# A change to a kernel

A Trainium2 kernel in raw Bass for eight cores. Each change is traced through the code before it is run; then its result is given, and at the end why.

## The inputs

From the reference program:

~~~python
D_MODEL = 1024
BATCH = 8
SEQ = 2048
DEPTH = 4
DEC_BATCH = 128
DEC_SEQ = 8
PAST_LEN = 16384
PAGE_SIZE = 128
POOL_WINDOWS = (2, 4, 8, 16)
N_POOL_GROUPS = len(POOL_WINDOWS)
POOL_GROUP_DIM = D_MODEL // 8
WIDTH_A = N_POOL_GROUPS * POOL_GROUP_DIM
POOL_BUF = max(POOL_WINDOWS) - 1
CHUNK = 128
N_SGU_HEADS = 8
SGU_HEAD_DIM = D_MODEL // N_SGU_HEADS
WIDTH_B = N_SGU_HEADS * SGU_HEAD_DIM
D_FF = 4 * D_MODEL
D_IN = WIDTH_A + 2 * WIDTH_B + 2 * D_MODEL
EPS = 1e-6
kernel_name = "pool_sgu_gated_hybrid_step"
def setup_inputs(seed: int = 0) -> dict:
    key = jax.random.key(seed)
    ks = jax.random.split(key, 24)
    f32 = jnp.float32
    def nrm(k, shape, scale):
        return jax.random.normal(k, shape, f32) * scale
    return {
        "x_prompt": nrm(ks[0], (BATCH, SEQ, D_MODEL), 1.0),
        "x_sample": nrm(ks[1], (DEC_BATCH, DEC_SEQ, D_MODEL), 1.0),
        "state_pool": nrm(ks[2], (DEPTH, DEC_BATCH, POOL_BUF, WIDTH_A), 1.0),
        "w_in": nrm(ks[3], (DEPTH, D_MODEL, D_IN), D_MODEL ** -0.5),
        "w_pool_grp": nrm(ks[4], (DEPTH, N_POOL_GROUPS, POOL_GROUP_DIM, POOL_GROUP_DIM), POOL_GROUP_DIM ** -0.5),
        "pool_scale": 1.0 + nrm(ks[5], (DEPTH, WIDTH_A), 0.1),
        "w_spatial": nrm(ks[6], (DEPTH, N_SGU_HEADS, CHUNK, CHUNK), 0.1),
        "b_spatial": 1.0 + nrm(ks[7], (DEPTH, N_SGU_HEADS, CHUNK), 0.1),
        "ln_v_g": 1.0 + nrm(ks[8], (DEPTH, WIDTH_B), 0.05),
        "ln_v_b": nrm(ks[9], (DEPTH, WIDTH_B), 0.02),
        "w_branch_a": nrm(ks[10], (DEPTH, WIDTH_A, D_MODEL), WIDTH_A ** -0.5),
        "w_branch_b": nrm(ks[11], (DEPTH, WIDTH_B, D_MODEL), WIDTH_B ** -0.5),
        "w_out": nrm(ks[12], (DEPTH, D_MODEL, D_MODEL), D_MODEL ** -0.5),
        "w_up": nrm(ks[13], (DEPTH, D_MODEL, D_FF), D_MODEL ** -0.5),
        "w_down": nrm(ks[14], (DEPTH, D_FF, D_MODEL), D_FF ** -0.5),
        "g_pre_mix": 1.0 + nrm(ks[15], (DEPTH, D_MODEL), 0.05),
        "g_post_mix": 1.0 + nrm(ks[16], (DEPTH, D_MODEL), 0.05),
        "g_pre_ffn": 1.0 + nrm(ks[17], (DEPTH, D_MODEL), 0.05),
        "g_post_ffn": 1.0 + nrm(ks[18], (DEPTH, D_MODEL), 0.05),
    }
~~~

## The kernel

This version passes the check below. Parts that the changes do not touch are left out, as marked.

~~~python
import numpy as np
from collections import deque
from contextlib import ExitStack
import concourse.bass as bass
import concourse.mybir as mybir
from concourse.bass_utils import run_bass_kernel_spmd
F32 = mybir.dt.float32
BF16 = mybir.dt.bfloat16
I32 = mybir.dt.int32
AF = mybir.ActivationFunctionType
ALU = mybir.AluOpType
D = 1024
DIN = 4608
DFF = 4096
DEPTH = 4
NCORES = 8
SEQ = 2048
EPS = 1e-6
TMAX = 768
NTOK = SEQ + 128
BLOCKS = [(0, 768, False), (768, 768, False), (1536, 512, True)]
C_A, C_U, C_V, C_GA, C_GB = 0, 512, 1536, 2560, 3584
NSLOT = 4
SLOT_ELEMS = 4096
ROT_BANKS = [0, 1, 2, 3, 4, 5]
AUX_BANKS = [6, 7]
NRING = 24
NX = 6
GRAN = 32
NSG = 5
SAME_ENGINE_SYNC = True
class Sched:
# ... lines 33 to 39 left out
        self.lw = {}
# ... lines 41 to 48 left out
    def add_sem(self, key):
        name = "s_" + "_".join(str(k) for k in (key if isinstance(key, tuple) else (key,)))
        self.sems[key] = self.es.enter_context(self.nc.semaphore(name))
        self.val[key] = 0
    def op(self, eng, reads, writes, emit, semkey=None, inc=1, extra=()):
        e = self.eng[eng]
        own = semkey if semkey is not None else eng
        deps = {}
        def add(d):
            if d is None:
                return
            k, v = d
            if k == eng and (eng == "pe" or not SAME_ENGINE_SYNC):
                return
            if deps.get(k, 0) < v:
                deps[k] = v
        for r in reads:
            add(self.lw.get(r))
        for w in writes:
            add(self.lw.get(w))
            for k, v in self.rd.get(w, {}).items():
                add((k, v))
        for d in extra:
            add(d)
        for k, v in deps.items():
            if self.seen[eng].get(k, 0) >= v:
                continue
            e.wait_ge(self.sems[k], v)
            self.seen[eng][k] = v
        inst = emit(e)
        self.val[own] += inc
        inst.then_inc(self.sems[own], inc)
        tick = (own, self.val[own])
        for w in writes:
            self.lw[w] = tick
            self.rd[w] = {}
        for r in reads:
            d = self.rd.setdefault(r, {})
            if d.get(own, 0) < tick[1]:
                d[own] = tick[1]
        return tick
    def dma(self, reads, writes, out, in_):
        i = self.ring
        self.ring = (self.ring + 1) % NRING
        key = ("d", i)
        prev = (key, self.val[key])
        return self.op("sp", reads, writes, lambda e: e.dma_start(out=out, in_=in_), semkey=key, inc=16,
                       extra=(prev,) if prev[1] > 0 else ())
    def finish(self):
        e = self.eng["sp"]
        for i in range(NRING):
            key = ("d", i)
            if self.val[key] > 0:
                e.wait_ge(self.sems[key], self.val[key])
def build():
    nc = bass.Bass("TRN2", target_bir_lowering=False)
    def din(name, shape):
        return nc.dram_tensor(name, shape, F32, kind="ExternalInput").ap()
    def dout(name, shape):
        return nc.dram_tensor(name, shape, F32, kind="ExternalOutput").ap()
# ... lines 109 to 135 left out
    with es:
        S = Sched(nc, es)
        def sb(name, shape, dt):
            return es.enter_context(nc.sbuf_tensor(name, shape, dt))
        hT = sb("hT", [128, 8, NTOK], BF16)
        R = sb("R", [128, 32 * TMAX], BF16)
        oT = sb("oT", [128, 6, 1024], F32)
# ... lines 143 to 146 left out
        wslot = [sb(f"wslot{i}", [128, SLOT_ELEMS], BF16) for i in range(NSLOT)]
        AW = 896
        LD = 16
# ... lines 150 to 178 left out
        rr = sb("rr", [128, 8], F32)
        epsq = sb("epsq", [128, 8], F32)
        nra = sb("nra", [128, 8], F32)
        nry = sb("nry", [128, 8], F32)
        nrt = sb("nrt", [128, 8], F32)
# ... lines 184 to 188 left out
        ps = [es.enter_context(nc.psum_tensor(f"ps{i}", [128, 512], F32)) for i in range(8)]
        st = {"rot": 0, "aux": 0, "sg": 0, "x": 0, "slot": 0, "alt": 0, "sqj": 0, "htok": 0}
        def nxt(name, n):
            v = st[name]
            st[name] = (v + 1) % n
            return v
        def bank():
            return ROT_BANKS[nxt("rot", len(ROT_BANKS))]
        def aux():
            return AUX_BANKS[nxt("aux", len(AUX_BANKS))]
        def alt_eng():
            st["alt"] ^= 1
            return "act" if st["alt"] else "dve"
        def copy_op(eng, reads, writes, out, in_):
            if eng == "act":
                return S.op("act", reads, writes, lambda e: e.activation(out=out, in_=in_, func=AF.Copy))
            return S.op("dve", reads, writes, lambda e: e.tensor_copy(out=out, in_=in_))
        def span(lo, hi):
            return [("R", q) for q in range(lo // GRAN, (hi + GRAN - 1) // GRAN)]
        def chunk(base, c, t0, n):
            return span(base + c * TMAX + t0, base + c * TMAX + t0 + n)
        def chunks(base, cs, t0, n):
            return [k for c in cs for k in chunk(base, c, t0, n)]
        def b3row(i, f0=0, n=1024):
            return span(O_B3 + i * 1024 + f0, O_B3 + i * 1024 + f0 + n)
        def aek(g, lo, hi):
            return span(O_AE + 2 * (g * AW + lo), O_AE + 2 * (g * AW + hi))
        def hk(t0, n):
            return [("hT", t) for t in range(t0 // 128, (t0 + n) // 128)]
        xfree = deque(range(NX))
        def xslot():
            v = xfree.popleft()
            return v, xin[v], ("xin", v)
        def xdone(slot):
            xfree.append(slot[0])
        bgq = deque()
        pace = {"rate": 0.0, "acc": 0.0}
        def set_pace(total):
            pace["rate"] = len(bgq) / total
            pace["acc"] = 0.0
        def tick(weight):
            pace["acc"] += pace["rate"] * weight
            while bgq and pace["acc"] >= 1.0:
                pace["acc"] -= 1.0
                for f in bgq.popleft():
                    f()
        def bg_step():
            for f in bgq.popleft():
                f()
        def drain_bg():
            while bgq:
                for f in bgq.popleft():
                    f()
        class Steps:
            def __init__(self):
                self.at = {}
            def add(self, step, f):
                self.at.setdefault(step, []).append(f)
            def flush(self):
                if self.at:
                    bgq.extend(self.at.get(q, []) for q in range(max(self.at) + 1))
        slab_list = deque()
        sfree = deque(range(NSLOT))
        sready = deque()
        def pump(limit=NSLOT, extra=()):
            while sfree and slab_list and limit > 0:
                limit -= 1
                src_ap, kc, ncols = slab_list.popleft()
                s = sfree.popleft()
                dst = wslot[s][:, 0:kc * ncols].rearrange("p (k n) -> p k n", k=kc)
                S.op("pool", [], [("wslot", s)], lambda e, dst=dst, src_ap=src_ap: e.dma_start(out=dst, in_=src_ap),
                     semkey=("w", s), inc=16, extra=extra)
                sready.append((s, dst))
        def take():
            return sready.popleft()
        def release(slab):
            sfree.append(slab[0])
            pump()
        def wview(w2d, c0, ncols):
            return w2d.rearrange("(k p) n -> p k n", p=128)[:, :, c0:c0 + ncols]
        def lngcol(l, c):
            return pcB[:, l * 8 + c: l * 8 + c + 1]
        def pscol(l, g):
            return pcB[:, 32 + l * 4 + g: 32 + l * 4 + g + 1]
        def x_src(tile):
            return xs if tile == 16 else xp[128 * tile:128 * (tile + 1), :]
        def x_dst(tile):
            return ys if tile == 16 else yp[128 * tile:128 * (tile + 1), :]
        def proj_group(kc, lhs_fn, rhs_fn, reads, N, b=None, start=True, stop=True):
            if b is None:
                b = bank()
            def emit(e):
                last = None
                for k in range(kc):
                    last = e.matmul(ps[b][:, 0:N], lhsT=lhs_fn(k), rhs=rhs_fn(k), start=(start and k == 0),
                                    stop=(stop and k == kc - 1))
                return last
            S.op("pe", reads, [("ps", b)], emit)
            return b
        def load_rows(which, kind, l):
            S.dma([], [("grow", which)], grow[which][:], g_all[kind][l:l + 1, :].broadcast_to([128, 1024]))
        def evict_out(b, i, half, between=None):
            q = nxt("sqj", 2)
            S.op("act", [("ps", b)], [("sqj", q), ("ssh", half, i)],
                 lambda e: e.activation(out=sqj[q][:, 0:512], in_=ps[b][:, 0:512], func=AF.Square,
                                        accum_out=ssh[half][:, i:i + 1]))
            if between is not None:
                between()
            S.op("dve", [("ps", b), ("grow", 0)], [("oT", i, half), ("ps", b)],
                 lambda e: e.tensor_tensor(out=oT[:, i, half * 512:(half + 1) * 512], in0=ps[b][:, 0:512],
                                           in1=grow[0][:, half * 512:(half + 1) * 512], op=ALU.mult))
        def sum_halves(n):
            S.op("dve", [("ssh", h, i) for h in range(2) for i in range(n)], [("ssq", i) for i in range(n)],
                 lambda e: e.tensor_tensor(out=ssq[:, 0:n], in0=ssh[0][:, 0:n], in1=ssh[1][:, 0:n], op=ALU.add))
        def square_acc(i, dst, dkey):
            q = nxt("sqj", 2)
            S.op("act", [("oT", i, 0), ("oT", i, 1)], [("sqj", q), dkey],
                 lambda e: e.activation(out=sqj[q][:, :], in_=oT[:, i, :], func=AF.Square, accum_out=dst))
        def newton(n, akeys, emit_a, dst, dkey):
            S.op("dve", akeys, ["nra"], emit_a)
            ai, ti, yi = (t[:, 0:n].bitcast(I32) for t in (nra, nrt, nry))
            a, t, y = nra[:, 0:n], nrt[:, 0:n], nry[:, 0:n]
            S.op("dve", ["nra"], ["nrt"],
                 lambda e: e.tensor_scalar(out=ti, in0=ai, scalar1=1, scalar2=None, op0=ALU.logical_shift_right))
            S.op("dve", ["nrt"], ["nry"],
                 lambda e: e.tensor_scalar(out=yi, in0=ti, scalar1=-1.0, scalar2=float(0x5f3759df), op0=ALU.mult, op1=ALU.add))
            for it in range(3):
                S.op("dve", ["nry"], ["nrt"], lambda e: e.tensor_tensor(out=t, in0=y, in1=y, op=ALU.mult))
                S.op("dve", ["nrt", "nra"], ["nrt"],
                     lambda e: e.scalar_tensor_tensor(out=t, in0=t, scalar=-0.5, in1=a, op0=ALU.mult, op1=ALU.mult))
                out, okey = (dst, dkey) if it == 2 else (y, "nry")
                S.op("dve", ["nrt", "nry"], [okey],
                     lambda e, out=out: e.scalar_tensor_tensor(out=out, in0=t, scalar=1.5, in1=y, op0=ALU.add, op1=ALU.mult))
        def rsqrt(n, corr):
            keys = [("ssq", i) for i in range(n)]
            if corr:
                newton(n, keys + ["epsq"],
                       lambda e: e.scalar_tensor_tensor(out=nra[:, 0:n], in0=ssq[:, 0:n], scalar=1.0 / 1024.0,
                                                        in1=epsq[:, 0:n], op0=ALU.mult, op1=ALU.add), rr[:, 0:n], "rr")
            else:
                newton(n, keys,
                       lambda e: e.tensor_scalar(out=nra[:, 0:n], in0=ssq[:, 0:n], scalar1=1.0 / 1024.0, scalar2=EPS,
                                                 op0=ALU.mult, op1=ALU.add), rr[:, 0:n], "rr")
        def eps_term(tiles):
            n, t0 = len(tiles), tiles[0]
            S.op("dve", [("ms", t) for t in tiles], ["epsq"],
                 lambda e: e.tensor_scalar(out=epsq[:, 0:n], in0=ms[:, t0:t0 + n], scalar1=1.0 / 1024.0, scalar2=EPS,
                                           op0=ALU.mult, op1=ALU.add))
            S.op("dve", ["epsq"], ["epsq"],
                 lambda e: e.scalar_tensor_tensor(out=epsq[:, 0:n], in0=epsq[:, 0:n], scalar=EPS, in1=epsq[:, 0:n],
                                                  op0=ALU.mult, op1=ALU.mult))
        def make_h(i, norm, qh):
            okeys = [("oT", i, 0), ("oT", i, 1)]
            if norm:
                S.op("dve", okeys + ["rr", ("grow", 1)], [("htok", qh)],
                     lambda e: e.scalar_tensor_tensor(out=htok[qh][:, :], in0=oT[:, i, :], scalar=rr[:, i:i + 1],
                                                      in1=grow[1][:], op0=ALU.mult, op1=ALU.mult))
            else:
                S.op("dve", okeys + [("grow", 1)], [("htok", qh)],
                     lambda e: e.tensor_tensor(out=htok[qh][:, :], in0=oT[:, i, :], in1=grow[1][:], op=ALU.mult))
        def trans_h(tile, qh, eng="act"):
            b = aux()
            pv = ps[b][:, :].bitcast(BF16).rearrange("p (c t) -> p c t", c=8)
            def emit(e):
                last = None
                for c in range(8):
                    last = e.transpose(out=pv[:, c, :], in_=htok[qh][:, c * 128:(c + 1) * 128], identity=ident16[:])
                return last
            S.op("pe", [("htok", qh), "ident16"], [("ps", b)], emit)
            copy_op(eng, [("ps", b)], [("hT", tile)], hT[:, :, tile * 128:(tile + 1) * 128], pv)
        def h_steps(P, at, tiles, norm, pitch):
            for i, tile in enumerate(tiles):
                q = {}
                def mk(i=i, q=q):
                    q["q"] = nxt("htok", 2)
                    make_h(i, norm, q["q"])
                P.add(at + pitch * i, mk)
                P.add(at + pitch * i + pitch, lambda tile=tile, q=q: trans_h(tile, q["q"]))
            return at + pitch * (len(tiles) - 1) + 3
        def init_steps(tiles):
            P = Steps()
            n = len(tiles)
            for i, tile in enumerate(tiles):
                P.add(i, lambda i=i, tile=tile: S.dma([], [("oT", i, 0), ("oT", i, 1)], oT[:, i, :], x_src(tile)))
                P.add(i + 5, lambda i=i: square_acc(i, ssq[:, i:i + 1], ("ssq", i)))
            P.add(n + 7, lambda: rsqrt(n, False))
            h_steps(P, n + 8, tiles, True, 1)
            P.flush()
        def post(i, tile, slot):
            S.op("dve", [("oT", i, 0), ("oT", i, 1), "rr", slot[2]], [("oT", i, 0), ("oT", i, 1)],
                 lambda e: e.scalar_tensor_tensor(out=oT[:, i, :], in0=oT[:, i, :], scalar=rr[:, i:i + 1],
                                                  in1=slot[1][:], op0=ALU.mult, op1=ALU.add))
            S.dma([("oT", i, 0), ("oT", i, 1)], [("xd", tile)], x_dst(tile), oT[:, i, :])
            xdone(slot)
        def xload(tile, first_x):
            slot = xslot()
            S.dma([] if first_x else [("xd", tile)], [slot[2]], slot[1][:], x_src(tile) if first_x else x_dst(tile))
            return slot
        def boundary_steps(l, kind, tiles, more, pre):
            n = len(tiles)
            P = Steps()
            slots = {}
            first_x = l == 0 and kind == 0
            def ld(i):
                slots[i] = xload(tiles[i], first_x)
            def stat(i):
                if kind == 0:
                    square_acc(i, ms[:, tiles[i]:tiles[i] + 1], ("ms", tiles[i]))
                else:
                    square_acc(i, ssq[:, i:i + 1], ("ssq", i))
            def start():
                sum_halves(n)
                rsqrt(n, kind == 1)
            for i in range(min(pre, n)):
                ld(i)
            if more:
                P.add(0, lambda: load_rows(1, 2 if kind == 0 else 0, l if kind == 0 else l + 1))
            if kind == 1:
                P.add(0, lambda: eps_term(tiles))
            P.add(1, start)
            p = 4
            for i in range(n):
                if i >= pre:
                    P.add(p - 4 + 2 * i, lambda i=i: ld(i))
                P.add(p + 2 * i, lambda i=i: post(i, tiles[i], slots[i]))
                if more:
                    P.add(p + 3 + 2 * i, lambda i=i: stat(i))
            if more and kind == 0:
                h_steps(P, p + 1, tiles, False, 2)
            elif more:
                e = p + 3 + 2 * (n - 1)
                P.add(e + 2, lambda: rsqrt(n, False))
                h_steps(P, e + 4, tiles, True, 2)
            P.flush()
        def prep_steps(l):
            sl = {}
            def ld_wsp():
                sl["wsp"] = xslot()
                S.dma([], [sl["wsp"][2]], sl["wsp"][1][:].rearrange("p (h s) -> p h s", h=8), w_sp[l].rearrange("h t s -> t h s"))
                sl["bsb"] = xslot()
                S.dma([], [sl["bsb"][2]], sl["bsb"][1][:], b_sp[l:l + 1, :].broadcast_to([128, 1024]))
                sl["bb"] = xslot()
                S.dma([], [sl["bb"][2]], sl["bb"][1][:], ln_b[l:l + 1, :].broadcast_to([128, 1024]))
                sl["wpg"] = xslot()
                S.dma([], [sl["wpg"][2]], sl["wpg"][1][:, 0:512].rearrange("p (g d) -> p g d", g=4), w_pg[l].rearrange("g c d -> c g d"))
            def casts():
                S.op("dve", [sl["wpg"][2]], ["wpg"],
                     lambda e: e.tensor_copy(out=wpg[:].rearrange("p g d -> p (g d)"), in_=sl["wpg"][1][:, 0:512]))
                S.op("dve", [sl["bb"][2]], ["bb16"], lambda e: e.tensor_copy(out=bb16[:], in_=sl["bb"][1][:]))
                xdone(sl["wpg"])
                xdone(sl["bb"])
            def release_stage():
                xdone(sl["wsp"])
                xdone(sl["bsb"])
            def wm(h0):
                b = aux()
                def emit(e):
                    last = None
                    for hh in range(4):
                        last = e.transpose(out=ps[b][:, hh * 128:(hh + 1) * 128],
                                           in_=sl["wsp"][1][:, (h0 + hh) * 128:(h0 + hh + 1) * 128], identity=ident[:])
                    return last
                S.op("pe", [sl["wsp"][2], "ident"], [("ps", b)], emit)
                S.op("dve", [("ps", b), "trilT"], [("WmT", h0)],
                     lambda e: e.tensor_tensor(out=WmT[:, h0:h0 + 4, :], in0=ps[b][:, :].rearrange("p (a t) -> p a t", a=4),
                                               in1=trilT[:].unsqueeze(1).broadcast_to([128, 4, 128]), op=ALU.mult))
            def ws(h0):
                b = aux()
                def emit(e):
                    last = None
                    for hh in range(4):
                        last = e.matmul(ps[b][:, hh * 128:(hh + 1) * 128], lhsT=rep16[:, :],
                                        rhs=WmT[:, h0 + hh, 0:8].unsqueeze(1).broadcast_to([128, 16, 8]), start=True, stop=True)
                    return last
                S.op("pe", [("WmT", h0), "rep16"], [("ps", b)], emit)
                S.op("dve", [("ps", b), "bmask"], [("WsT", h0)],
                     lambda e: e.tensor_tensor(out=WsT[:, h0:h0 + 4, :], in0=ps[b][:, :].rearrange("p (a t) -> p a t", a=4),
                                               in1=bmask[:].unsqueeze(1).broadcast_to([128, 4, 128]), op=ALU.mult))
            def cc(h0, samp):
                b = aux()
                Wt, wkey = (WsT, "WsT") if samp else (WmT, "WmT")
                def emit(e):
                    last = None
                    for hh in range(4):
                        last = e.matmul(ps[b][:, hh * 128:(hh + 1) * 128], lhsT=bb16[:, (h0 + hh) * 128:(h0 + hh + 1) * 128],
                                        rhs=Wt[:, h0 + hh, :], start=True, stop=True)
                    return last
                S.op("pe", [(wkey, h0), "bb16"], [("ps", b)], emit)
# ... lines 477 to 488 left out
            P = Steps()
# ... lines 490 to 499 left out
            P.add(10 if l else 7, lambda: cc(4, False))
            P.add(11 if l else 8, lambda: cc(0, True))
            P.add(12 if l else 9, lambda: cc(4, True))
            P.add(12 if l else 9, release_stage)
            P.flush()
        blk_tiles = [list(range(0, 6)), list(range(6, 12)), list(range(12, 17))]
        stg_next = deque()
        def load_state(l):
            slot = xslot()
            view = slot[1][:, :].rearrange("p (a f) -> p a f", a=2)
            for hh in range(2):
                S.dma([], [slot[2]], view[0:120, hh, :], sp_in[l, hh * 120:(hh + 1) * 120, :])
            stg_next.append(slot)
        def mix_phase(l, bi, between=None):
            p0, npr, samp = BLOCKS[bi]
            T = npr + (128 if samp else 0)
            NT = T // 128
            subs = [(0, 384), (384, T - 384)]
            SBASE = LD + npr
            H = p0
            first = l == 0 and bi == 0
            W_A, W_V, W_U, W_GA, W_GB = 1.3, 0.15, 0.15, 0.7, 1.7
            set_pace(8 * W_A + 2 * NT * W_V + 16 * W_U + 16 * W_GA + 15 * W_GB)
            vs = xslot() if samp else None
            if samp:
# ... lines 525 to 527 left out
            def v_group(slab, half, i):
                slh, svh = slab
                issamp = samp and i == NT - 1
                b = proj_group(8, lambda k: hT[:, k, H + i * 128:H + (i + 1) * 128], lambda k: svh[:, k, :],
                               [("wslot", slh)] + hk(H + i * 128, 128), 512)
                if issamp:
                    S.op("act", [("ps", b)], [vs[2]],
                         lambda e: e.activation(out=vs[1][:, half * 512:(half + 1) * 512],
                                                in_=ps[b][:, 0:512], func=AF.Gelu_apprx_tanh))
                    S.op("dve", [vs[2]], [("vstats", i, half)],
                         lambda e: e.bn_stats(out=vstats[:, i, half, :], in_=vs[1][:, half * 512:(half + 1) * 512]))
                else:
                    S.op("act", [("ps", b)], b3row(i, half * 512, 512),
                         lambda e: e.activation(out=B3[:, i, half * 512:(half + 1) * 512], in_=ps[b][:, 0:512],
                                                func=AF.Gelu_apprx_tanh))
                    S.op("dve", b3row(i, half * 512, 512), [("vstats", i, half)],
                         lambda e: e.bn_stats(out=vstats[:, i, half, :], in_=B3[:, i, half * 512:(half + 1) * 512]))
            allae = [k for g in range(4) for k in aek(g, 0, LD)]
            if bi == 0:
                S.op("dve", [], allae, lambda e: e.memset(aext[:, :, 0:LD], 0.0))
            else:
                S.op("dve", ["atail"], allae, lambda e: e.tensor_copy(out=aext[:, :, 1:LD], in_=atail[:, :, :]))
            def samp_state():
                for hh in range(2):
                    b = aux()
                    def emit(e, b=b, hh=hh):
                        last = None
                        for g in range(4):
                            last = e.transpose(out=ps[b][:, g * 128:g * 128 + 120], in_=stg[0:120, hh, g * 128:(g + 1) * 128],
                                               identity=ident[0:120, 0:120])
                        return last
                    S.op("pe", [stk, "ident"], [("ps", b)], emit)
                    for g in range(4):
# ... lines 561 to 563 left out
                        copy_op("dve", [("ps", b)], aek(g, lo, lo + 8 * 23), dst, srcp)
                S.dma([], [("sps_old", l)], sps[l, :, 0:7, :],
                      sp_in[l].rearrange("(q r) f -> q r f", r=15)[:, 8:15, :])
            anw = xslot() if samp else None
# ... lines 568 to 594 left out
                    def emit(e, b=b):
                        last = None
                        for g in range(4):
                            last = e.transpose(out=ps[b][0:15, g * 128:(g + 1) * 128], in_=aext[:, g, npr + LD - 15:npr + LD],
                                               identity=ident[:])
                        return last
# ... lines 601 to 606 left out
                    def emit2(e, b=b):
                        last = None
                        for g in range(4):
                            last = e.transpose(out=ps[b][:, g * 128:(g + 1) * 128], in_=anw[1][:, g * 128:(g + 1) * 128],
                                               identity=ident[:])
                        return last
# ... lines 613 to 622 left out
                    def E(off, length):
                        return aext[:, g, LD + c0 + off: LD + c0 + off + length]
                    def Tm(t, off, length):
                        return t[:, 15 + off: 15 + off + length]
# ... lines 627 to 630 left out
                    def E(off, length):
                        return aext[:, g, SBASE:SBASE + 368].rearrange("p (q r) -> p q r", r=23)[
                            :, :, 15 + off:15 + off + length]
                    def Tm(t, off, length):
                        return t[:, 0:368].rearrange("p (q r) -> p q r", r=23)[:, :, 15 + off:15 + off + length]
# ... lines 636 to 670 left out
            def pooling(seg):
                out = []
                for (gA, gB) in ((3, 2), (1, 0)):
                    A = pool_chain(gA, seg, tmpA[0], tmpA[1], [("tmpA", 0), ("tmpA", 1)], t3, "t3")
                    Bc = pool_chain(gB, seg, tmpB[0], tmpB[1], [("tmpB", 0), ("tmpB", 1)], t3p, "t3p")
                    for i in range(max(len(A), len(Bc))):
                        if i < len(A):
                            out.append(A[i])
                        if i < len(Bc):
                            out.append(Bc[i])
                return out
            def u_group(slab, h, n, n0, N):
                sl, sv = slab
                hh = h % 4
                b = proj_group(8, lambda k: sv[:, k, hh * 128:(hh + 1) * 128], lambda k: hT[:, k, H + n0:H + n0 + N],
                               [("wslot", sl)] + hk(H + n0, N), N)
                S.op("act", [("ps", b)], chunk(O_B0, h, n0, N),
                     lambda e: e.activation(out=B0[:, h, n0:n0 + N], in_=ps[b][:, 0:N], func=AF.Gelu_apprx_tanh))
# ... lines 689 to 702 left out
            def samp_v():
                i = NT - 1
                S.op("act", [vs[2], "vrs", "vnm"], b3row(i),
                     lambda e: e.activation(out=B3[:, i, :], in_=vs[1][:, :], func=AF.Identity,
                                            scale=vrs[:, i:i + 1], bias=vnm[:, i:i + 1]))
            def samp_out():
                i = NT - 1
                S.op("act", [vs[2], "vrs", "vnm"], [vs[2]],
                     lambda e: e.activation(out=vs[1][:, :], in_=vs[1][:, :], func=AF.Identity,
                                            scale=vrs[:, i:i + 1], bias=vnm[:, i:i + 1]))
                rows = []
                for src in (ln_g, ln_b):
                    row = xslot()
                    S.dma([], [row[2]], row[1][:], src[l:l + 1, :].broadcast_to([128, 1024]))
                    rows.append(row)
                return rows
            def samp_out2(rows):
                for row, op in zip(rows, (ALU.mult, ALU.add)):
                    S.op("dve", [vs[2], row[2]], [vs[2]],
                         lambda e, row=row, op=op: e.tensor_tensor(out=vs[1][:, :], in0=vs[1][:, :], in1=row[1][:], op=op))
                    xdone(row)
                S.dma([vs[2]], [("svs", l)], svs[l], vs[1][:, :])
                xdone(vs)
# ... lines 726 to 740 left out
            def pool_ops(k):
                for _ in range(k):
                    if pq:
                        pq.popleft()()
            for half in range(2):
                slab = take()
                for i in range(NT):
                    v_group(slab, half, i)
                    pool_ops(3 if samp else 2)
                    if half == 0 and i == 2:
                        a_outputs()
                    if first:
# ... lines 753 to 758 left out
            def wpg_stage(n, n0, N):
                for g in (3, 2, 1, 0):
                    ck = chunk(O_DT, g, n0, N)
                    b = proj_group(1, lambda k: wpg[:, g, :], lambda k: dT[:, g, n0:n0 + N], ["wpg"] + ck, N)
                    S.op("act", [("ps", b), "pcB"], ck,
                         lambda e, b=b, g=g: e.activation(out=dT[:, g, n0:n0 + N], in_=ps[b][:, 0:N], func=AF.Copy,
                                                          scale=pscol(l, g)))
            if l == 0 and bi == 0:
                while not prep_done["v"]:
                    bg_step()
                set_pace(16 * W_U + 16 * W_GA + 15 * W_GB)
            def spatial(h, n, n0, N):
                tiles = list(range(n0 // 128, (n0 + N) // 128))
                b = bank()
                h4 = (h // 4) * 4
                def emit(e):
                    last = None
                    for ti, i in enumerate(tiles):
                        Wt = WsT if (samp and i == NT - 1) else WmT
                        last = e.matmul(ps[b][:, ti * 128:(ti + 1) * 128], lhsT=B3[:, i, h * 128:(h + 1) * 128],
                                        rhs=Wt[:, h, :], start=True, stop=True)
                    return last
                S.op("pe", [k for i in tiles for k in b3row(i, h * 128, 128)] + [("WmT", h4), ("WsT", h4)], [("ps", b)], emit)
                npt = len(tiles) - (1 if (samp and tiles[-1] == NT - 1) else 0)
                if npt > 0:
                    S.op("dve", [("ps", b), ("Cm", h4), "pcB"], [("ps", b)],
                         lambda e: e.scalar_tensor_tensor(
                             out=ps[b][:, 0:npt * 128].rearrange("p (a t) -> p a t", a=npt),
                             in0=ps[b][:, 0:npt * 128].rearrange("p (a t) -> p a t", a=npt),
                             scalar=lngcol(l, h), in1=Cm[:, h, :].unsqueeze(1).broadcast_to([128, npt, 128]),
                             op0=ALU.mult, op1=ALU.add))
                if npt < len(tiles):
                    S.op("dve", [("ps", b), ("Cs", h4), "pcB"], [("ps", b)],
                         lambda e: e.scalar_tensor_tensor(
                             out=ps[b][:, npt * 128:(npt + 1) * 128], in0=ps[b][:, npt * 128:(npt + 1) * 128],
                             scalar=lngcol(l, h), in1=Cs[:, h, :], op0=ALU.mult, op1=ALU.add))
                ck = chunk(O_B0, h, n0, N)
                S.op("dve", [("ps", b)] + ck, ck,
                     lambda e: e.tensor_tensor(out=B0[:, h, n0:n0 + N], in0=B0[:, h, n0:n0 + N],
                                               in1=ps[b][:, 0:N], op=ALU.mult))
            SLAG = 10
            for idx in range(16):
# ... lines 801 to 805 left out
                if idx % 8 == 7:
                    release(slab)
                if samp and idx == SLAG - 1:
                    samp_v()
                if idx in (9, 12):
# ... lines 811 to 816 left out
            def gate(idx, key):
# ... lines 818 to 823 left out
                b = proj_group(8, lambda k: sv[:, k, jj * 128:(jj + 1) * 128], lambda k: hT[:, k, H + n0:H + n0 + N],
                               [("wslot", sl)] + hk(H + n0, N), N)
                q = nxt("sg", NSG)
                sgq[key, idx] = q
                S.op("act", [("ps", b)], [("sg", q)],
                     lambda e: e.activation(out=sgring[q][:, 0:N], in_=ps[b][:, 0:N], func=AF.Sigmoid))
                if idx % 8 == 7:
                    release(gsl[key])
            def branch_a(idx):
# ... lines 833 to 838 left out
                b = proj_group(4, lambda k: sv[:, k, j * 128:(j + 1) * 128], lambda k: dT[:, k, n0:n0 + N],
                               [("wslot", sl)] + chunks(O_DT, range(4), n0, N), N)
                S.op("dve", [("ps", b), ("sg", q)], chunk(O_AE, j, n0, N),
                     lambda e: e.tensor_tensor(out=B2[:, j, n0:n0 + N], in0=ps[b][:, 0:N], in1=sgring[q][:, 0:N], op=ALU.mult))
                if idx == 15:
                    release(gsl["ba"])
            def branch_b(idx):
# ... lines 846 to 852 left out
                b = proj_group(8, lambda k: sv[:, k, jj * 128:(jj + 1) * 128], lambda k: B0[:, k, n0:n0 + N],
                               [("wslot", sl)] + chunks(O_B0, range(8), n0, N), N)
                S.op("dve", [("ps", b), ("sg", q)], [("ps", b)],
                     lambda e: e.tensor_tensor(out=ps[b][:, 0:N], in0=ps[b][:, 0:N], in1=sgring[q][:, 0:N], op=ALU.mult))
                ck = chunk(O_AE, j, n0, N)
                S.op("dve", [("ps", b)] + ck, ck,
# ... lines 859 to 862 left out
            for idx in range(18):
# ... lines 864 to 868 left out
                if idx >= 2:
                    branch_a(idx - 2)
                    tick(W_GA)
                if samp and idx == 2:
                    rows = samp_out()
            for idx in range(18):
                if idx < 16:
                    gate(idx, "b")
                if idx >= 2:
                    branch_b(idx - 2)
                    tick(W_GB)
                if samp and idx == 4:
                    samp_out2(rows)
            drain_bg()
            if bi == 1:
                load_state(l)
            for half in range(2):
                slab = take()
                sl, sv = slab
                for i in range(NT):
                    b = proj_group(8, lambda k: B2[:, k, i * 128:(i + 1) * 128], lambda k: sv[:, k, :],
                                   [("wslot", sl)] + chunks(O_AE, range(8), i * 128, 128), 512)
                    evict_out(b, i, half)
                release(slab)
        def ffn_phase(l, bi):
            p0, npr, samp = BLOCKS[bi]
            T = npr + (128 if samp else 0)
            NT = T // 128
            subs = [(0, 384), (384, T - 384)]
            H = p0
            final = l == DEPTH - 1 and bi == 2
            tiles = blk_tiles[bi]
            set_pace(64 + 3 * NT * 1.35 - 3)
            for s8 in range(8):
                slab = take()
                sl, sv = slab
                for jj in range(4):
                    j = s8 * 4 + jj
                    for n, (n0, N) in enumerate(subs):
                        b = proj_group(8, lambda k: sv[:, k, jj * 128:(jj + 1) * 128], lambda k: hT[:, k, H + n0:H + n0 + N],
                                       [("wslot", sl)] + hk(H + n0, N), N)
                        ck = chunk(0, j, n0, N)
                        S.op("act", [("ps", b)], ck,
                             lambda e: e.activation(out=fT[:, j, n0:n0 + N], in_=ps[b][:, 0:N], func=AF.Relu))
                        S.op("dve", ck, ck,
                             lambda e: e.tensor_tensor(out=fT[:, j, n0:n0 + N], in0=fT[:, j, n0:n0 + N],
                                                       in1=fT[:, j, n0:n0 + N], op=ALU.mult))
                        tick(1.0)
                release(slab)
                if s8 == 0:
                    load_rows(0, 3, l)
            xs_slots = {}
            def finish_scale(i):
                S.op("dve", [("ssh", 0, i), ("ssh", 1, i)], [("fs", i)],
                     lambda e: e.tensor_tensor(out=ssq[:, i:i + 1], in0=ssh[0][:, i:i + 1], in1=ssh[1][:, i:i + 1], op=ALU.add))
                S.op("dve", [("fs", i), "epsq"], [("fs", i)],
                     lambda e: e.scalar_tensor_tensor(out=rr[:, i:i + 1], in0=ssq[:, i:i + 1], scalar=1.0 / 1024.0,
                                                      in1=epsq[:, i:i + 1], op0=ALU.mult, op1=ALU.add))
                S.op("act", [("fs", i)], [("fs", i)],
                     lambda e: e.activation(out=rr[:, i:i + 1], in_=rr[:, i:i + 1], func=AF.Ln))
                S.op("act", [("fs", i)], [("fs", i), "rr"],
                     lambda e: e.activation(out=rr[:, i:i + 1], in_=rr[:, i:i + 1], func=AF.Exp, scale=-0.5))
            for half in range(2):
                banks = [bank() for _ in range(NT)]
                for ks in range(4):
                    slab = take()
                    sl, sv = slab
                    if half == 0 and ks == 3:
                        drain_bg()
                        if final:
                            eps_term(tiles)
                            for i in range(NT):
                                xs_slots[i] = xload(tiles[i], False)
                    for i in range(NT):
                        proj_group(8, lambda k: fT[:, ks * 8 + k, i * 128:(i + 1) * 128], lambda k: sv[:, k, :],
                                   [("wslot", sl)] + chunks(0, range(ks * 8, ks * 8 + 8), i * 128, 128), 512,
                                   b=banks[i], start=(ks == 0), stop=(ks == 3))
                        if half == 0 and ks < 3:
                            tick(1.35)
                        if ks == 3:
                            if final and half == 1:
                                evict_out(banks[i], i, half, lambda: finish_scale(i))
                                if i > 0:
                                    post(i - 1, tiles[i - 1], xs_slots[i - 1])
                            else:
                                evict_out(banks[i], i, half)
                    release(slab)
            if final:
                post(NT - 1, tiles[NT - 1], xs_slots[NT - 1])
        for l in range(DEPTH):
            w_in_l = w_in[l]
            for bi in range(3):
                for c0 in (C_A, C_V, C_V + 512, C_U, C_U + 512, C_GA):
                    slab_list.append((wview(w_in_l, c0, 512), 8, 512))
                slab_list.append((wview(w_ba[l], 0, 1024), 4, 1024))
                slab_list.append((wview(w_in_l, C_GA + 512, 512), 8, 512))
                for half in range(2):
                    slab_list.append((wview(w_in_l, C_GB + 512 * half, 512), 8, 512))
                    slab_list.append((wview(w_bb[l], 512 * half, 512), 8, 512))
                for half in range(2):
                    slab_list.append((wview(w_out[l], 512 * half, 512), 8, 512))
            for bi in range(3):
                for s8 in range(8):
                    slab_list.append((wview(w_up[l], 512 * s8, 512), 8, 512))
                for half in range(2):
                    for ks in range(4):
                        slab_list.append((wview(w_down[l, 1024 * ks:1024 * (ks + 1), :], 512 * half, 512), 8, 512))
        S.dma([], [("oT", 0, 0), ("oT", 0, 1)], oT[:, 0, :], x_src(0))
        S.dma([], ["ident"], ident[:], c_ident)
        load_rows(1, 0, 0)
        for i in range(1, 6):
            S.dma([], [("oT", i, 0), ("oT", i, 1)], oT[:, i, :], x_src(i))
        pump(1, (S.lw[("oT", 0, 0)],))
        pump(NSLOT, (S.lw[("oT", 5, 0)],))
        S.op("dve", ["ident"], ["ident16"], lambda e: e.tensor_copy(out=ident16[:], in_=ident[:]))
        def first_scale(i):
            square_acc(i, ssq[:, i:i + 1], ("ssq", i))
            S.op("act", [("ssq", i)], [("fs", i)], lambda e: e.activation(out=rr[:, i:i + 1], in_=ssq[:, i:i + 1], func=AF.Ln,
                                                                         bias=EPS, scale=1.0 / 1024.0))
            S.op("act", [("fs", i)], [("fs", i), "rr"],
                 lambda e: e.activation(out=rr[:, i:i + 1], in_=rr[:, i:i + 1], func=AF.Exp, scale=-0.5))
        def first_h(i):
            q = nxt("htok", 2)
            okeys = [("oT", i, 0), ("oT", i, 1)]
            S.op("dve", okeys + [("fs", i), ("grow", 1)], [("htok", q)],
                 lambda e: e.scalar_tensor_tensor(out=htok[q][:, :], in0=oT[:, i, :], scalar=rr[:, i:i + 1],
                                                  in1=grow[1][:], op0=ALU.mult, op1=ALU.mult))
            trans_h(i, q, "dve")
        for i in range(6):
            first_scale(i)
        for i in range(3):
            first_h(i)
        def second_part():
            for i in range(3, 6):
                first_h(i)
        S.dma([], ["trilT"], trilT[:], c_tril)
        S.dma([], ["bmask"], bmask[:], c_bmask)
        S.dma([], ["invcnt"], invcnt[:].rearrange("p g w -> p (g w)"), c_invcnt)
        rp_slot = xslot()
        _, rp, rpk = rp_slot
        S.dma([], [rpk], rp[:, 0:128], c_rep)
        S.op("dve", [rpk], ["rep16"], lambda e: e.tensor_copy(out=rep16[:], in_=rp[:, 0:128]))
        xdone(rp_slot)
        pst_slot = xslot()
        _, pst, pstk = pst_slot
        S.dma([], [pstk], pst[0:32, 0:128], ln_g.rearrange("l (c p) -> (l c) p", p=128))
        S.dma([], [pstk], pst[32:48, 0:128], pool_scale.rearrange("l (c p) -> (l c) p", p=128))
        prep_done = {"v": False}
        def pcb():
            b = aux()
            S.op("pe", [pstk, "ident"], [("ps", b)],
                 lambda e: e.transpose(out=ps[b][:, 0:48], in_=pst[0:48, 0:128], identity=ident[0:48, 0:48]))
            S.op("dve", [("ps", b)], ["pcB"], lambda e: e.tensor_copy(out=pcB[:], in_=ps[b][:, 0:48]))
            xdone(pst_slot)
        def mark():
            prep_done["v"] = True
        bgq.append([pcb])
        prep_steps(0)
        bgq.append([mark])
        init_steps(blk_tiles[1])
        init_steps(blk_tiles[2])
        for l in range(DEPTH):
            for bi in range(3):
                mix_phase(l, bi, second_part if l == 0 and bi == 0 else None)
                boundary_steps(l, 0, blk_tiles[bi], True, 2 if bi == 1 else 5)
            for bi in range(3):
                if bi == 0 and l + 1 < DEPTH:
                    prep_steps(l + 1)
                ffn_phase(l, bi)
                if l < DEPTH - 1 or bi < 2:
                    boundary_steps(l, 1, blk_tiles[bi], l < DEPTH - 1, 5)
        drain_bg()
        S.finish()
    return nc
_CONSTS = None
def _consts():
    global _CONSTS
    if _CONSTS is None:
        ident = np.eye(128, dtype=np.float32)
        s = np.arange(128)
        tril = (s[:, None] <= s[None, :]).astype(np.float32)
        bmask = ((s[:, None] // 8) == (s[None, :] // 8)).astype(np.float32)
        rep = np.zeros((128, 128), np.float32)
        rep[s % 8, s] = 1.0
        inv = np.zeros((4, 15), np.float32)
        for g, w in enumerate((2, 4, 8, 16)):
            for pos in range(15):
                inv[g, pos] = 1.0 / min(w, pos + 1)
        invcnt = np.ascontiguousarray(np.broadcast_to(inv.reshape(1, 60), (128, 60)))
        _CONSTS = dict(c_ident=ident, c_tril=tril, c_bmask=bmask, c_rep=rep, c_invcnt=invcnt)
    return _CONSTS
_NC = None
def kernel(x_prompt, x_sample, state_pool, w_in, w_pool_grp, pool_scale, w_spatial, b_spatial,
           ln_v_g, ln_v_b, w_branch_a, w_branch_b, w_out, w_up, w_down,
           g_pre_mix, g_post_mix, g_pre_ffn, g_post_ffn):
    global _NC
    f = lambda a: np.ascontiguousarray(np.asarray(a, dtype=np.float32))
    if _NC is None:
        _NC = build()
    nc = _NC
    x_prompt = f(x_prompt); x_sample = f(x_sample); state_pool = f(state_pool)
    shared = dict(w_in=f(w_in), w_pg=f(w_pool_grp), pool_scale=f(pool_scale), w_sp=f(w_spatial),
                  b_sp=f(b_spatial).reshape(DEPTH, 1024), ln_g=f(ln_v_g), ln_b=f(ln_v_b), w_ba=f(w_branch_a),
                  w_bb=f(w_branch_b), w_out=f(w_out), w_up=f(w_up), w_down=f(w_down), g_pre_mix=f(g_pre_mix),
                  g_post_mix=f(g_post_mix), g_pre_ffn=f(g_pre_ffn), g_post_ffn=f(g_post_ffn))
    shared.update(_consts())
    in_maps = []
    for c in range(NCORES):
        m = dict(shared)
        m["xp"] = x_prompt[c]
        m["xs"] = np.ascontiguousarray(x_sample[16 * c:16 * (c + 1)].reshape(128, D))
        m["sp"] = np.ascontiguousarray(state_pool[:, 16 * c:16 * (c + 1)].reshape(DEPTH, 240, 512))
        in_maps.append(m)
    res = run_bass_kernel_spmd(nc, in_maps, core_ids=list(range(NCORES)))
    r = res.results
    y_prompt = np.stack([r[c]["yp"] for c in range(NCORES)], axis=0)
# ... lines 1085 to 1091 left out
~~~

## The check

Each version is built for the chip and then run in the instruction-level simulator with its race detector on. The run must end, and the outputs must be finite and agree with the reference within bounds. A version can fail by a data race, a semaphore race, a deadlock, NaN or inf, wrong values, a read of memory that it has not written, or a refusal by the build. The simulator fills memory that was never written with NaN and refuses most reads of bytes that still belong to an earlier tile.

## Change 1, to the kernel above

~~~diff
--- before.py
+++ after.py
@@ -372,7 +372,7 @@
                 P.add(i, lambda i=i, tile=tile: S.dma([], [("oT", i, 0), ("oT", i, 1)], oT[:, i, :], x_src(tile)))
                 P.add(i + 5, lambda i=i: square_acc(i, ssq[:, i:i + 1], ("ssq", i)))
             P.add(n + 7, lambda: rsqrt(n, False))
-            h_steps(P, n + 8, tiles, True, 1)
+            h_steps(P, n + 8, tiles, True, 2)
             P.flush()
         def post(i, tile, slot):
             S.op("dve", [("oT", i, 0), ("oT", i, 1), "rr", slot[2]], [("oT", i, 0), ("oT", i, 1)],
@@ -924,10 +924,31 @@
                 S.op("dve", [("fs", i), "epsq"], [("fs", i)],
                      lambda e: e.scalar_tensor_tensor(out=rr[:, i:i + 1], in0=ssq[:, i:i + 1], scalar=1.0 / 1024.0,
                                                       in1=epsq[:, i:i + 1], op0=ALU.mult, op1=ALU.add))
+            def finish_tile(i):
+                slot = xs_slots[i]
                 S.op("act", [("fs", i)], [("fs", i)],
                      lambda e: e.activation(out=rr[:, i:i + 1], in_=rr[:, i:i + 1], func=AF.Ln))
-                S.op("act", [("fs", i)], [("fs", i), "rr"],
+                S.op("act", [("fs", i)], [("fs", i)],
                      lambda e: e.activation(out=rr[:, i:i + 1], in_=rr[:, i:i + 1], func=AF.Exp, scale=-0.5))
+                for half in range(2):
+                    c0 = half * 512
+                    ok = ("oT", i, half)
+                    if half == 0 and i < NT - 1:
+                        S.op("act", [ok, ("fs", i)], [ok],
+                             lambda e: e.activation(out=oT[:, i, c0:c0 + 512], in_=oT[:, i, c0:c0 + 512], func=AF.Copy,
+                                                    scale=rr[:, i:i + 1]))
+                        S.op("pool", [ok, slot[2]], [ok],
+                             lambda e: e.tensor_tensor(out=oT[:, i, c0:c0 + 512], in0=oT[:, i, c0:c0 + 512],
+                                                       in1=slot[1][:, c0:c0 + 512], op=ALU.add))
+                    else:
+                        S.op("dve", [ok, ("fs", i), slot[2]], [ok],
+                             lambda e: e.scalar_tensor_tensor(out=oT[:, i, c0:c0 + 512], in0=oT[:, i, c0:c0 + 512],
+                                                              scalar=rr[:, i:i + 1], in1=slot[1][:, c0:c0 + 512],
+                                                              op0=ALU.mult, op1=ALU.add))
+                    S.dma([("oT", i, half)], [("xd", tiles[i], half)], x_dst(tiles[i])[:, c0:c0 + 512], oT[:, i, c0:c0 + 512])
+            if final:
+                S.op("dve", [], ["nra"], lambda e: e.memset(nra[:, :], 1.0))
+                S.op("act", ["nra"], ["nrt"], lambda e: e.activation(out=nrt[:, :], in_=nra[:, :], func=AF.Ln))
             for half in range(2):
                 banks = [bank() for _ in range(NT)]
                 for ks in range(4):
@@ -949,12 +970,12 @@
                             if final and half == 1:
                                 evict_out(banks[i], i, half, lambda: finish_scale(i))
                                 if i > 0:
-                                    post(i - 1, tiles[i - 1], xs_slots[i - 1])
+                                    finish_tile(i - 1)
                             else:
                                 evict_out(banks[i], i, half)
                     release(slab)
             if final:
-                post(NT - 1, tiles[NT - 1], xs_slots[NT - 1])
+                finish_tile(NT - 1)
         for l in range(DEPTH):
             w_in_l = w_in[l]
             for bi in range(3):
@@ -973,12 +994,18 @@
                 for half in range(2):
                     for ks in range(4):
                         slab_list.append((wview(w_down[l, 1024 * ks:1024 * (ks + 1), :], 512 * half, 512), 8, 512))
-        S.dma([], [("oT", 0, 0), ("oT", 0, 1)], oT[:, 0, :], x_src(0))
+        def first_x(i, after=()):
+            S.dma(list(after), [("oT", i, 0), ("oT", i, 1)], oT[:, i, :], x_src(i))
+        S.op("dve", [], ["nra"], lambda e: e.memset(nra[:, :], 1.0))
+        S.op("act", ["nra"], ["nrt"], lambda e: e.activation(out=nrt[:, :], in_=nra[:, :], func=AF.Ln))
+        first_x(0)
+        load_rows(1, 0, 0)
         S.dma([], ["ident"], ident[:], c_ident)
-        load_rows(1, 0, 0)
-        for i in range(1, 6):
-            S.dma([], [("oT", i, 0), ("oT", i, 1)], oT[:, i, :], x_src(i))
-        pump(1, (S.lw[("oT", 0, 0)],))
+        first_x(1)
+        first_x(2)
+        pump(1, (S.lw[("oT", 1, 0)],))
+        for i in range(3, 6):
+            first_x(i, [("wslot", 0)])
         pump(NSLOT, (S.lw[("oT", 5, 0)],))
         S.op("dve", ["ident"], ["ident16"], lambda e: e.tensor_copy(out=ident16[:], in_=ident[:]))
         def first_scale(i):
@@ -1030,7 +1057,7 @@
         for l in range(DEPTH):
             for bi in range(3):
                 mix_phase(l, bi, second_part if l == 0 and bi == 0 else None)
-                boundary_steps(l, 0, blk_tiles[bi], True, 2 if bi == 1 else 5)
+                boundary_steps(l, 0, blk_tiles[bi], True, 2 if bi > 0 else 5)
             for bi in range(3):
                 if bi == 0 and l + 1 < DEPTH:
                     prep_steps(l + 1)
~~~

### Trace

1. The hunks, in order.
 - `init_steps`: pitch of `h_steps` 1 → 2. Touches `htok`, `hT`, `rr`, aux banks 6 and 7, and the length of `bgq`.
 - `ffn_phase`: `finish_scale` is split, and a new `finish_tile` does Ln, Exp, scaling, residual add and two half-row stores. Touches `rr`, `oT`, `xin` slots, `yp`/`ys`, and the engines act, pool, dve and sp. A warm-up memset and Ln use `nra` and `nrt`.
 - The down loop and its tail call `finish_tile` instead of `post`.
 - Start-up: a second warm-up, a new `first_x`, reordered loads, tiles 3 to 5 given a read of `("wslot", 0)`, first `pump` tied to tile 1.
 - Main loop: kind-0 `boundary_steps` gets `pre` 2 for bi = 2 as well.

2. Pitch in `init_steps`. `P.add(at + pitch * i, mk)` and `P.add(at + pitch * i + pitch, ...trans_h)`. For n = 6, at = 14: mk 0 at 14; trans 0, then mk 1, at 16; mk 3 at 20; trans 5 at 26. At a shared step, trans i was added before mk i+1, so at most one `htok` half is pending within the chain. For n = 5 the last trans is step 23. `drain_bg()` stands ahead of the first `evict_out` in `mix_phase`, so all of it is emitted before block 0 overwrites `oT` and before block 1 reads `hT`.

3. Does the longer queue reach `oT` 3..5 before `second_part` has read them? Some prep lines are left out, but printed adds put its last step at 9 for l = 0, so `bgq` is 1 + 10 + 1 + 27 + 24 = 63. `set_pace` divides by 10.4 + 1.8 + 2.4 + 11.2 + 25.5 = 51.3, a rate of 1.23 per unit (52 steps and 1.01 before). The load of `oT[3]` is the 16th step. `v_group` at i = 3 needs `hT` tile 3, so `second_part` must be emitted before it, when at most about 10.4 + 0.45 units are spent: 13 steps. Steps 13 touches only `oT[0]`, already read by `first_h(0)`. The `htok` rotation also cannot be caught between mk and trans, as mk is step 27. Closed by the counts.

4. Start-up loads. `pump(1, (S.lw[("oT", 1, 0)],))` makes pool wait for tile 1, then load slot 0 and raise `("w", 0)` to 16. `first_x(3)` to `first_x(5)` pass `[("wslot", 0)]` as reads, so sp waits for `("w", 0)` >= 16. Then `pump(NSLOT, (S.lw[("oT", 5, 0)],))` makes pool wait for tile 5. The chain tile 1 → slot 0 → tiles 3..5 → slots 1..3 has no loop back; `load_rows`, `ident` and tile 2 are issued ahead of the sp wait.

5. Can `("w", 0)` move to 32 while sp still waits for 16? `op` records the reads: `d[own] = tick[1]` files the `("d", i)` ticks as readers of `("wslot", 0)`. The next load of slot 0 adds `self.rd.get(w, {})`, so pool waits for those DMAs first. A wait for the full 16 is what the Trainium skill's DMA page requires for landed data.

6. Name `first_x`. `xload` has it as parameter and `boundary_steps` assigns it locally, so neither sees the new function. `first_scale` and `first_h` still read `("oT", i, *)`, `("fs", i)` and `("grow", 1)`, written by the moved loads under those keys.

7. Warm-ups. The memset writes all of `nra` [128, 8]; Ln reads it under "nra" and writes "nrt". Ln(1) = 0 is finite. A later `newton` writes "nra" and "nrt" and therefore waits for the act read and write. Could the second warm-up split a Newton run in `bgq`? `newton` emits all its ops within one call, and the result is already in `rr` before the memset is emitted. No value is lost.

8. `finish_scale(i)` leaves mean-square plus eps in `rr[:, i:i+1]` under `("fs", i)`, after the Square of half 1 has written `("ssh", 1, i)`. Trips for NT = 5: i = 0 evicts 0; i = 1 evicts 1 then `finish_tile(0)`; i = 4 evicts 4 then `finish_tile(3)`; the tail runs `finish_tile(4)`. `half` inside `finish_tile` is local, and emits run at once inside `S.op`, so captured names have the right values.

9. The dropped "rr" write. Every reader in `finish_tile` names `("fs", i)`: the act Copy, and the dve `scalar_tensor_tensor`. Last writer is the act Exp, so dve waits for act and act waits for its own tick, since `add` skips only "pe" here. No later `post` reads `rr`. Earlier `post` reads are on dve and drained at half 0, ks = 3, in front of the dve write in `finish_scale`; act's writes wait on that dve tick.

10. Half 0, i < 4: act scales `oT[:, i, 0:512]` in place with `AF.Copy` and an AP scale. The Trainium skill's ScalarE page gives scale as a per-partition pointer, and it is applied before the function. Then pool adds `slot[1][:, 0:512]`. Both operands are fp32 SBUF, which GpSimd may reach, PSUM not being involved. Pool waits for the act tick under `("oT", i, 0)` and the `xin` DMA under `slot[2]`. The store waits for the pool tick. Half 1, and both halves of tile 4, use dve with the same keys.

11. Does the plain pool op have a semaphore? `own` is "pool" here, whereas weight loads pass `semkey=("w", s)`. The creation of `sems["pool"]` falls in the left-out `__init__`; no printed line decides it.

12. Can pool block weight loads? `finish_tile` is first called at half 1, ks = 3, on the last slab: `slab_list` is empty then, so no load stands behind the add. Act's Copy needs only dve and act ticks already issued. No cycle.

13. DRAM. The store now writes `("xd", tile, half)`, a fresh key, so sp does not wait directly on the `xload` that reads the same rows. But pool and dve both wait for `slot[2]`, which is that read's completion, and the store waits for them. Earlier writes of the rows were waited for by `xload` through `("xd", tile)`. Halves are disjoint columns, and `S.finish` waits for every ring.

14. Slots. `finish_tile` never calls `xdone`. Five of six slots are taken at half 0, ks = 3, after `drain_bg`, and this is the last phase, so nothing pops afterwards.

15. `pre` = 2 at bi = 2: ld 0 and 1 up front, ld 2 at step 4, ld 3 at 6, ld 4 at 8; posts at 4, 6, 8, 10, 12. Post 0 is added before ld 2 at step 4, so few slots are held, fewer than the five before. `prep_steps(l + 1)` is flushed behind these and takes its four slots after the last post. Each `post` reads `slots[i]` set four steps earlier.

16. Weighing: the riskiest new access is the pool add in place on `oT` half 0, fed by act and a DMA and read by the store; `S.op("pool", [ok, slot[2]], [ok], ...` orders all three. The left-out semaphore setup is the residual doubt. No step leads to a failure, so the forecast is that the version passes.

Verdict before the run: it passes the check (chance of passing: 82 in 100).

### Result

The version passed the check. It also gave the right result on a Trainium2 chip.

## Why change 1 passed

A near version was refused by the build:

~~~text
ValueError: I-41258: Engine Pool is invalid for TensorScalarPtr instruction. Must be DVE. A scalar_tensor_tensor runs only on the Vector engine (DVE), and the compiler refuses the program. Use nc.vector.scalar_tensor_tensor
  line 964, in ffn_phase: finish_tile(i - 1)
  line 935, in finish_tile: S.op("pool" if half == 0 and i < NT - 1 else "dve", [("oT", i, half), ("fs", i), slot[2]], [("oT", i, half)],
  line 78, in op: inst = emit(e)
  line 936, in <lambda>: lambda e: e.scalar_tensor_tensor(out=oT[:, i, c0:c0 + 512], in0=oT[:, i, c0:c0 + 512],
~~~

From that version to this one:

~~~diff
--- before.py
+++ after.py
@@ -933,8 +933,17 @@
                 for half in range(2):
                     c0 = half * 512
-                    S.op("pool" if half == 0 and i < NT - 1 else "dve", [("oT", i, half), ("fs", i), slot[2]], [("oT", i, half)],
-                         lambda e: e.scalar_tensor_tensor(out=oT[:, i, c0:c0 + 512], in0=oT[:, i, c0:c0 + 512],
-                                                          scalar=rr[:, i:i + 1], in1=slot[1][:, c0:c0 + 512],
-                                                          op0=ALU.mult, op1=ALU.add))
+                    ok = ("oT", i, half)
+                    if half == 0 and i < NT - 1:
+                        S.op("act", [ok, ("fs", i)], [ok],
+                             lambda e: e.activation(out=oT[:, i, c0:c0 + 512], in_=oT[:, i, c0:c0 + 512], func=AF.Copy,
+                                                    scale=rr[:, i:i + 1]))
+                        S.op("pool", [ok, slot[2]], [ok],
+                             lambda e: e.tensor_tensor(out=oT[:, i, c0:c0 + 512], in0=oT[:, i, c0:c0 + 512],
+                                                       in1=slot[1][:, c0:c0 + 512], op=ALU.add))
+                    else:
+                        S.op("dve", [ok, ("fs", i), slot[2]], [ok],
+                             lambda e: e.scalar_tensor_tensor(out=oT[:, i, c0:c0 + 512], in0=oT[:, i, c0:c0 + 512],
+                                                              scalar=rr[:, i:i + 1], in1=slot[1][:, c0:c0 + 512],
+                                                              op0=ALU.mult, op1=ALU.add))
                     S.dma([("oT", i, half)], [("xd", tiles[i], half)], x_dst(tiles[i])[:, c0:c0 + 512], oT[:, i, c0:c0 + 512])
             if final:
~~~

The riskiest place is the half-0 branch of `finish_tile`, which moves work to Pool. The near version gave Pool the fused `scalar_tensor_tensor`. The build stopped at that line with "Engine Pool is invalid for TensorScalarPtr instruction. Must be DVE". The rule comes from the message.

This version splits the operation. `S.op("act", [ok, ("fs", i)], [ok], ...` multiplies by `rr[:, i:i + 1]` through the `scale` operand. `S.op("pool", [ok, slot[2]], [ok], ...` then does a plain `tensor_tensor` add of the residual, an add that the skill's GPSIMD page describes on that engine. The fused form stays only under `S.op("dve", ...`.

The split adds an act-to-pool hand-over on the same 512 columns, which the shared key `ok` orders. Pool waits for the act tick and for the residual load under `slot[2]`, and the store reads `("oT", i, half)` and so waits for the pool tick. The wait for `slot[2]` also orders the store behind the `xload` that read the same DRAM rows, although the store's key `("xd", tiles[i], half)` is new.

The build accepts this form, and both the simulator and the chip gave the right result.

The trace in hindsight. The forecast was right. Steps 10 and 13 carry it: they order act, pool, the residual load and the store. Step 10 tested Pool's memory reach and dtype, not whether Pool accepts the instruction, which is where the near version failed.

Step 6 is false in "written by the moved loads under those keys" for `("fs", i)`: the act Ln and Exp of `first_scale` write that key, and the moved loads write only `("oT", i, *)` and `("grow", 1)`. Step 8 is false in "mean-square plus eps": the added term is `epsq[:, i:i + 1]`, which `eps_term` makes `EPS` times the square of `ms / 1024 + EPS`. Step 15 is false in "Each `post` reads `slots[i]` set four steps earlier": that holds for i = 2, 3 and 4, while slots 0 and 1 are loaded up front, before any step.

Step 3's counts rest partly on left-out prep lines. Step 11 left `sems["pool"]` open because `__init__` is left out; the accepted build and the pass settle it.

To carry over. When a fused vector operation is moved to Pool, check that Pool accepts that instruction, not only that it reaches the memory; if the operation is split over two engines, check that each part reads and writes the key that the next part and the store wait on.
